# A change to a kernel

A Trainium2 kernel in raw Bass. Each change is traced through the code before it is run; then its result is given, and at the end why.

## The inputs

From the reference program:

~~~python
D_MODEL = 1024
BATCH = 1
SEQ = 512
DEPTH = 1
CHUNK = 64
N_MEM = 256
D_MIX = D_MODEL
D_RNN = D_MIX // 2
D_ATT = D_MIX - D_RNN
N_RNN_BLOCKS = 8
RNN_BLOCK = D_RNN // N_RNN_BLOCKS
CONV_WIDTH = 4
RG_LRU_C = 8.0
N_ATT_HEADS = 8
ATT_HEAD_DIM = D_ATT // N_ATT_HEADS
LEFT_CHUNKS = 8
BAND = (LEFT_CHUNKS + 1) * CHUNK
REL_CLIP = 128
N_XHEADS = 4
XHEAD_DIM = D_MODEL // N_XHEADS
N_GROUPS = 4
EXPERTS_PER_GROUP = 8
N_EXPERTS = N_GROUPS * EXPERTS_PER_GROUP
TOP_K = 2
D_EXPERT = D_MODEL // 2
MOE_BLOCK = 128
D_IN_PROJ = 2 * D_RNN + 3 * D_ATT
EPS = 1e-6
NEG_INF = -1e30
DEPTH_2 = 2
GRID_W = 64
D_MIX_2 = D_MODEL
GROUP_W = D_MIX_2 // 4
HEAD_DIM = 64
CONV_A_WIDTH = 31
GQA_HEADS = GROUP_W // HEAD_DIM
GQA_KV_HEADS = 2
CHUNK_2 = 128
SGU_GROUPS = GROUP_W // HEAD_DIM
SGU_GROUP_DIM = GROUP_W // SGU_GROUPS
MLA_HEADS = GROUP_W // HEAD_DIM
MLA_Q_LORA = 3 * D_MODEL // 16
MLA_KV_LORA = D_MODEL // 8
MLA_NOPE = 64
MLA_ROPE = 32
MLA_V = GROUP_W // MLA_HEADS
Q_BLOCK = 128
def setup_inputs(seed=0):
    out = dict(first_inputs(seed))
    for name, value in second_inputs(seed + 1).items():
        if name != "x":
            out[name + "_2"] = value
    return out
def setup_inputs(seed=0):
    import zlib
    import numpy as np
    out = dict(_drawn_inputs(seed))
    spreads = {}
    factors = {'rnn_ba': 5.763,
     'rnn_bx': 4.884,
     'gn_rnn_w': 2.887,
     'gn_att_w': 2.697,
     'ln2_w': 8.0,
     'mem_norm_w': 5.959,
     'router_group_b': 4.363,
     'router_expert_b': 5.729,
     'final_norm_w': 2.753,
     'conv_a_b_2': 8.0,
     'ln_a_g_2': 8.0,
     'ln_a_b_2': 8.0,
     'qk_norm_q_2': 8.0,
     'qk_norm_k_2': 8.0,
     'sgu_ln_g_2': 8.0,
     'sgu_ln_b_2': 8.0,
     'sgu_b_2': 8.0,
     'mla_q_norm_2': 8.0,
     'mla_kv_norm_2': 8.0,
     'ffn_conv_b_2': 6.622}
    for name, (base, spread) in spreads.items():
        noise = np.random.default_rng([zlib.crc32(name.encode()), seed]).standard_normal(out[name].shape)
        drawn = base * np.exp(spread * noise) if base else spread * noise
        out[name] = jnp.asarray(drawn.astype(out[name].dtype))
    for name, factor in factors.items():
        out[name] = (out[name] * factor).astype(out[name].dtype)
    return out
~~~

## The kernel

This version passes the check below. Parts that the changes do not touch are left out, as marked.

~~~python
from contextlib import ExitStack
import numpy as np
import concourse.bass as bass
from concourse import mybir
F32 = mybir.dt.float32
F32R = mybir.dt.float32r
U32 = mybir.dt.uint32
ALU = mybir.AluOpType
ACT = mybir.ActivationFunctionType
AX = mybir.AxisListType
P = 128
T = 512
TT = T // P
# ... lines 14 to 17 left out
HC = HALF // P
# ... lines 19 to 23 left out
GROUPS, EPG = 4, 8
EXPERTS = GROUPS * EPG
FE = 512
SLOT = 64
OVER = (2 * T - 1) // (SLOT + 1)
ABSENT = 2 * T
# ... lines 30 to 37 left out
FC = DFF // P
QL, KVL, ROPE = 192, 128, 32
HM = 96
ALPHA = float((2 * L2) ** 0.25)
# ... lines 42 to 58 left out
CONSTS = [("ident", P), ("ones", P), ("lower", P), ("pair", P), ("perm", P), ("perm32", P), ("desc", EPG), ("count", P), ("tok", 2 * TT)]
CK, NK = layout(CONSTS)
A_V, A_XK, A_XV, A_XQ = 16, 24, 32, 40
A_UNITS = (("w_in", 10), ("xk_w", 4), ("xv_w", 4), ("w_out", 4), ("xq_w", 4), ("xo_w", 4))
UA = sum(n for _, n in A_UNITS)
# ... lines 64 to 67 left out
    def do(self, ins):
        self.n += 1
        ins.then_inc(self.own, 1)
        self.last = (self.own, self.n)
        return self.last
    def tell(self, ins, sem, base=0):
        self.told[sem.name] = self.told.get(sem.name, 0) + 1
        ins.then_inc(sem, 1)
        self.last = (sem, base + self.told[sem.name])
        return self.last
    def wait(self, step=None):
        sem, n = step or self.last
        self.eng.wait_ge(sem, n)
def build(nc, A, out):
    with ExitStack() as ctx:
# ... lines 83 to 86 left out
        bank = [ctx.enter_context(nc.psum_tensor(f"bank{i}", [P, T], F32)) for i in range(8)]
        with ExitStack() as places:
# ... lines 89 to 92 left out
            SP = place("split_products", [P, FC, T])
# ... lines 94 to 99 left out
        S = sb("S", [P, FC, T])
# ... lines 101 to 103 left out
        X = sb("X", [P, DC, T])
# ... lines 105 to 110 left out
        stats = sb("stats", [P, 4, 32])
        small = sb("small", [P, 64])
# ... lines 113 to 118 left out
        ident = const("ident")
# ... lines 120 to 124 left out
        XR, XC, RG, IG, AD = (S[:, 4 * i:4 * i + 4, :] for i in range(5))
        MT = AUX[:, 0:4, :].rearrange("p a (b m) -> p (a b) m", m=MEM)
        MLO, MHI = (AUXR[:, 4 * i:4 * i + 4, :].rearrange("p a (b m) -> p (a b) m", m=MEM) for i in range(2))
        MSQ = S[:, 16:20, :].rearrange("p a (b m) -> p (a b) m", m=MEM)
        MSUM, MRSTD = S[:, 20, 0:MEM], S[:, 21, 0:MEM]
        LN1, HN = [S[:, c, :] for c in range(DC)], S[:, 8:16, :]
        BIAS = H[:, :, :]
        MIX, MIXL = AUXR[:, 0:8, :], [SP[:, c, :] for c in (16, 17, 18, 19, 4, 5, 6, 7)]
# ... lines 133 to 150 left out
        gatew = sb("gatew", [P, 2, HC, P])
# ... lines 152 to 156 left out
        def halves(j, t):
            return [(2 * j + i, slice(64 * i, 64 * i + 64), slice(t * P, (t + 1) * P)) for i in range(2)]
# ... lines 159 to 167 left out
        att_cfg.append(dict(pairs=pairs, depth=1, sems=att, dest=lambda c: S[:, 12 + c, :]))
        units = []
        QX = QKVG[:, 0:8, :]
        for h in range(XHEADS):
            for t in range(TT):
                units.append(dict(
                    scores=[(QX[:, 2 * h + c, t * P:(t + 1) * P], KM[:, 2 * h + c, :]) for c in range(2)],
                    keys=MEM, t=t, bias=None, pt=h % 2,
                    values=[(5 + c, slice(0, P), lambda kt, f=(2 * h + c) * P: VM[:, kt, f:f + P]) for c in range(2)],
                    out=[(2 * h, 5), (2 * h + 1, 6)] if t == TT - 1 else []))
        att_cfg.append(dict(units=units, sems=att, base=(HEADS * TT, HEADS // 2), dest=lambda c: XH[:, c, :], scale=float(D // XHEADS) ** -0.5))
        SS = S[:, 0:4, :]
        PT = S[:, 4:12, :].rearrange("p (a k) t -> p a k t", a=2)
# ... lines 181 to 185 left out
        route = sb("route", [P, 6, TT])
        nothing = sb("nothing", [P, 512])
# ... lines 188 to 190 left out
        idx_now = sb("idx_now", [P, 1], U32)
        rows_dram = nc.dram_tensor("rows_scratch", (T, D), F32).ap()
        HT = H[:, :, :].rearrange("p (t a) n -> p t (a n)", t=TT)
        XROW = S[:, 0:8, :].rearrange("p (t a) n -> p t (a n)", t=TT)
# ... lines 195 to 197 left out
        HR = S[:, 0:DC, :]
        RS2, RS2_SCORE, RS3 = (stats[:, 3, TT * i:TT * i + TT] for i in range(3))
        rt_at = [0]
        def rt(*dims):
            n = int(np.prod(dims))
            if rt_at[0] < T < rt_at[0] + n:
                rt_at[0] = T
            half, at = divmod(rt_at[0], T)
            assert half < 2 and at + n <= T
            rt_at[0] += n
            a = (S[:, 21, :], ext[:, 0:T])[half][:, at:at + n]
            if len(dims) == 1:
                return a
            names = "abcd"[:len(dims)]
            return a.rearrange(f"p ({' '.join(names)}) -> p {' '.join(names)}", **dict(zip(names, dims)))
        LG = nothing[:, 0:TT * NR].rearrange("p (t n) -> p t n", t=TT)
        hots = nothing[:, TT * NR:TT * NR + 2 * TT * EXPERTS].rearrange("p (w t n) -> p w t n", w=2, t=TT)
        hot_tok = S[:, 20, 0:2 * TT * EXPERTS].rearrange("p (w t n) -> p w t n", w=2, t=TT)
# ... lines 216 to 230 stand in the diff
        count_u = sb("count_u", [P, EXPERTS], U32)
        EWG = (QKVG[:, 8:16, :], MKV[:, :, :], ring[2][:, :, :])
        EWU = (AUX[:, :, :], ring[0][:, :, :], H[:, :, :])
        EWD = (QKVG[:, 0:8, :], ring[1][:, :, :], X[:, :, :])
        SETS = 3
        XSET, XBEFORE = EXPERTS % SETS, EXPERTS // SETS
        COMB = (0, 1, 3, 7)
        def as_f32(a):
            return a.bitcast(F32)
        s_rout = sem("router_landed")
        routed = sem("router_products")
        rows_turned, rows_laid, rows_stored = sem("rows_turned"), sem("rows_laid"), sem("rows_stored")
        r_exp, r_d, mask_done, slots_done = (sem(f"route_{n}") for n in ("exp", "dve", "mask", "slots"))
        counted_waits = sem("counted_waits")
        idx_laid = sem("lists_shifted")
        xb_landed = [sem(f"rows_gathered{i}") for i in range(2)]
        gu_landed, d_landed = ([sem(f"{n}_w_landed{s}") for s in range(SETS)] for n in ("gate_up", "down"))
        gu_used, dn_used = ([one, one, sem(f"{n}_w_used_last_set")] for n, one in ((n, sem(f"{n}_w_used")) for n in ("gate_up", "down")))
        x_turned, x_laid = sem("x_turned"), sem("x_laid")
        sg_done, pr_done = sem("silu_done"), sem("product_done")
        a_turned, a_laid, ys_laid = sem("a_turned"), sem("a_laid"), sem("y_laid")
        c_built, comb_done, acc_done = sem("combine_built"), sem("y_spread"), sem("y_added")
# ... lines 253 to 255 left out
        def wait_counted(eng, sem_, value):
            eng.wait_ge(sem_, value)
            eng.sem_inc(counted_waits, 1)
        def gate_up_read(b):
            s, u = b % SETS, b // SETS
            return (gu_used[s], u + 1) if s == XSET else (gu_used[s], 2 * u + s + 1)
        def down_read(b):
            s, u = b % SETS, b // SETS
            return (dn_used[s], u + 1) if s == XSET else (dn_used[s], 2 * u + s + 1)
        def extra_blocks(eng):
            return eng.value_load(table_u[0:1, 60:61], min_val=1, max_val=OVER)
        def moe_sync(sp):
            sp.wait_ge(wl_done, UA)
# ... lines 269 to 285 left out
            with sp.Fori(0, extra_blocks(sp)) as j:
                e = sp.value_load(table_u[0:1, bass.ds(j, 1)], min_val=0, max_val=EXPERTS - 1)
                wait_counted(sp, gu_used[XSET], j + XBEFORE)
                load_expert(sp, EWG[XSET], "expert_gate_w", e, gu_landed[XSET])
                load_expert(sp, EWU[XSET], "expert_up_w", e, gu_landed[XSET])
                wait_counted(sp, dn_used[XSET], j + XBEFORE)
                load_expert(sp, EWD[XSET], "expert_down_w", e, d_landed[XSET])
        def moe_gpsimd(pool, st):
            pool.dma_start(routw[:, :, :], A["router_w"].rearrange("(k p) n -> p k n", p=P)).then_inc(s_rout, 16)
# ... lines 295 to 306 stand in the diff
                    pool.wait_ge(x_turned, b - 1)
                gather(b % 2, idx[0:SLOT, b:b + 1])
            pool.wait_ge(idx_laid, 1)
            pool.wait_ge(x_turned, EXPERTS - 1)
            gather(0, idx_now[0:SLOT, 0:1])
            pool.wait_ge(slots_done, 1)
            with pool.Fori(0, extra_blocks(pool)) as j:
                wait_counted(pool, idx_laid, j * 3 + 4)
                gather(0, idx_now[0:SLOT, 0:1])
        def moe_tensor(pe):
            pe.wait_ge(res_free, 16)
            def rows(src, n):
# ... lines 319 to 321 left out
                for j in range(2):
                    for c in range(4):
                        mm = pe.transpose(bank[2 * (n % 2) + j][:, c * P:(c + 1) * P], src[:, 4 * j + c, t * P:(t + 1) * P], ident)
# ... lines 325 to 327 left out
            pe.wait_ge(mask_done, 1)
# ... lines 329 to 333 left out
            mm.then_inc(routed, 1)
            for t in range(TT):
                mm = pe.matmul(bank[7][:, 64:64 + EXPERTS], ones, M[:, t, :], start=(t == 0), stop=(t == TT - 1))
            def listed(out_, hot):
                for n in range(2 * TT):
                    mm = pe.matmul(out_, AT_RANK[:, n, :], hot(n), start=(n == 0), stop=(n == 2 * TT - 1))
# ... lines 340 to 350 stand in the diff
                    pe.matmul(bank[6][0:SLOT, :], XBT[i][:, k, :], EWU[s][:, k, :], start=(k == 0), stop=(k == DC - 1))
                    mm = pe.matmul(bank[6][SLOT:P, :], XBT[i][:, k, :], EWG[s][:, k, :], start=(k == 0), stop=(k == DC - 1))
                mm.then_inc(gu_used[s], 1)
            def turn_product():
                for c in range(HC):
                    mm = pe.transpose(bank[5][:, c * SLOT:(c + 1) * SLOT], SG[:, c * P:(c + 1) * P], ident[0:SLOT, 0:SLOT])
                mm.then_inc(a_turned, 1)
            def down(i, s, first):
                for k in range(HC):
                    for h in range(2):
                        half = h if first else 1 - h
                        mm = pe.matmul(bank[2][SLOT * half:SLOT * half + SLOT, :], AT[i][:, k, :], EWD[s][:, 2 * k + h, :], start=(k == 0), stop=(k == HC - 1))
# ... lines 363 to 374 stand in the diff
            def expert_down(b):
# ... lines 376 to 382 stand in the diff
            for b in range(EXPERTS):
                s = b % SETS
                pe.wait_ge(gu_landed[s], 32 * (b // SETS + 1))
                pe.wait_ge(x_laid, b + 1)
                if b:
# ... lines 388 to 402 stand in the diff
                if b:
# ... lines 404 to 410 stand in the diff
            pe.wait_ge(slots_done, 1)
            n_extra = extra_blocks(pe)
            with pe.Fori(0, n_extra) as j:
                wait_counted(pe, gu_landed[XSET], j * 32 + 32 * (XBEFORE + 1))
# ... lines 415 to 421 stand in the diff
                    spread(1, q)
# ... lines 423 to 434 stand in the diff
                spread(1, q)
            pe.wait_ge(y_out, 5)
            pe.wait_ge(y_root, 2)
            for c in range(DC):
                if c >= 4:
                    pe.wait_ge(in_ready, c - 3)
                for t in range(TT):
                    mm = pe.transpose(bank[4 + c % 4][:, t * P:(t + 1) * P], XL_ROWS[t][:, c * P:(c + 1) * P], ident)
# ... lines 443 to 445 left out
        def moe_vector(dve, st):
            def step(ins):
                st.do(ins)
                st.wait()
            dve.wait_ge(s_rout, 32)
            dve.wait_ge(a_rstd, 5)
            dve.wait_ge(routed, 1)
# ... lines 453 to 457 left out
            def first_of_max(vals, n, mx, tmp, hot):
                place = rt(TT, 1)
                step(dve.tensor_reduce(mx, vals, AX.X, ALU.max))
                step(dve.tensor_tensor(tmp, vals, mx.to_broadcast([P, TT, n]), ALU.is_equal))
                desc = konst[:, CK["desc"] + EPG - n:CK["desc"] + EPG]
                step(dve.tensor_tensor(tmp, tmp, desc[:, None, :].to_broadcast([P, TT, n]), ALU.mult))
                step(dve.tensor_reduce(place, tmp, AX.X, ALU.max))
                step(dve.tensor_tensor(hot, tmp, place.to_broadcast([P, TT, n]), ALU.is_equal))
            gmax, m1, g_hot, tmp4 = rt(TT, 1), rt(TT, 1), rt(TT, GROUPS), rt(TT, GROUPS)
            gd, m2 = act_exp
            big, esel, tmp8 = rt(TT, GROUPS, EPG), rt(TT, EPG), rt(TT, EPG)
            hot = [rt(TT, EPG) for w in range(2)]
            first_of_max(gl, GROUPS, gmax, tmp4, g_hot)
            step(dve.tensor_tensor(big, el, g_hot[:, :, :, None].to_broadcast([P, TT, GROUPS, EPG]), ALU.mult))
            step(dve.tensor_reduce(esel, big.rearrange("p t g e -> p t e g"), AX.X, ALU.add))
            first_of_max(esel, EPG, m1, tmp8, hot[0])
            step(dve.scalar_tensor_tensor(esel, hot[0], -3e38, esel, ALU.mult, ALU.add))
            first_of_max(esel, EPG, m2, tmp8, hot[1])
            for w in range(2):
                st.do(dve.tensor_tensor(hots[:, w, :, :].rearrange("p t (g e) -> p t g e", e=EPG), g_hot[:, :, :, None].to_broadcast([P, TT, GROUPS, EPG]),
                                        hot[w][:, :, None, :].to_broadcast([P, TT, GROUPS, EPG]), ALU.mult))
            st.wait()
            st.tell(dve.tensor_tensor(mask.rearrange("p t g e -> p t (g e)"), hots[:, 0, :, :], hots[:, 1, :, :], ALU.add), mask_done)
            st.tell(dve.tensor_tensor(gd, gl, gmax.to_broadcast([P, TT, GROUPS]), ALU.subtract), r_d)
            st.tell(dve.tensor_tensor(m2, m2, m1, ALU.subtract), r_d)
            flat_hots = hots.rearrange("p w t n -> p (w t) n")
            flat_tok = hot_tok.rearrange("p w t n -> p (w t) n")
            step(dve.tensor_tensor(flat_tok, flat_hots, const("tok", 2 * TT)[:, :, None].to_broadcast([P, 2 * TT, EXPERTS]), ALU.mult))
            dve.wait_ge(routed, 2)
            before = bank[6][:, 0:TT * EXPERTS].rearrange("p (t n) -> p t n", n=EXPERTS)
            step(dve.tensor_tensor(hot_rank, hots, before[:, None, :, :].to_broadcast([P, 2, TT, EXPERTS]), ALU.mult))
            rank = route[:, 2:4, :].rearrange("p w t -> p (w t)")
            flat_rank = hot_rank.rearrange("p w t n -> p (w t) n")
            step(dve.tensor_reduce(rank[:, :, None], flat_rank, AX.X, ALU.add))
# ... lines 492 to 497 stand in the diff
            step(dve.tensor_scalar(over_u, rest_u, 6, None, ALU.logical_shift_right))
            step(dve.tensor_scalar(rest_u, rest_u, SLOT - 1, None, ALU.bitwise_and))
            step(dve.tensor_copy(over_rank, over_u))
            step(dve.tensor_copy(rest, rest_u))
            dve.wait_ge(s_bias, 2)
# ... lines 503 to 508 stand in the diff
                st.do(dve.tensor_scalar(TOK[r, :], pair_tok, float(ABSENT), None, ALU.add))
            over, end, begin = (rt(EXPERTS) for i in range(3))
            step(dve.tensor_scalar(count_u[:, :], bank[7][:, 64:64 + EXPERTS], -1.0, 0.0, ALU.add, ALU.max))
# ... lines 512 to 514 left out
            step(dve.tensor_tensor(begin, end, over, ALU.subtract))
            cmp = S[0:1, 20, 0:OVER * EXPERTS].rearrange("p (b e) -> p b e", e=EXPERTS)
            blk = konst[0:1, CK["count"]:CK["count"] + OVER]
            step(dve.tensor_tensor(cmp, end[0:1, None, :].to_broadcast([1, OVER, EXPERTS]), blk[:, :, None].to_broadcast([1, OVER, EXPERTS]), ALU.is_le))
# ... lines 519 to 534 stand in the diff
                step(dve.tensor_reduce(start[:, :, None], flat_rank, AX.X, ALU.add))
                step(dve.tensor_tensor(start, start, over_rank, ALU.add))
                step(dve.scalar_tensor_tensor(start, over_rank, 0.5, start, ALU.is_gt, ALU.mult))
                from_one = const("count")[:, 1:17]
                step(dve.tensor_tensor(hot_more, from_one[:, None, :].to_broadcast([P, 2 * TT, 16]), start[:, :, None].to_broadcast([P, 2 * TT, 16]), ALU.is_equal))
# ... lines 540 to 601 stand in the diff
            wait_counted(dve, acc_done, n_extra * 8 + last_added)
            for t in range(TT):
                for q in (2 * t, 2 * t + 1):
                    wait_counted(dve, comb_done, n_extra * 8 + last_added + q + 1)
                    add_rows(q)
                wait_counted(dve, acc_done, n_extra * 8 + last_added + 2 * t + 2)
                st.tell(dve.tensor_tensor_reduce(Y2[t], XROW[:, t, :], FROW, 1.0, 0.0, ALU.mult, ALU.add, s2[:, t:t + 1]), y_sum)
            vt, ve = rt(TT), rt(TT)
# ... lines 610 to 615 left out
            step(dve.scalar_tensor_tensor(vt, s3, 1.0 / D, vt, ALU.mult, ALU.subtract))
# ... lines 617 to 623 left out
            unit_low(dve, st, UA + 1)
            for c in range(DC):
                dve.wait_ge(xh_done, c + 1)
                st.tell(dve.tensor_tensor(XI[:, c, :], X[:, c, :], as_f32(XH[:, c, :]), ALU.subtract), xl_done)
            layer_vector(dve, st)
        def moe_scalar(act, st):
# ... lines 630 to 636 left out
            for i in range(2):
                act.wait_ge(r_d, i + 1)
                a = act_exp[i]
                st.tell(act.activation(a, a, ACT.Exp), r_exp)
            for t in range(TT):
                act.wait_ge(rows_turned, TT + t + 1)
                for j in range(2):
                    st.tell(act.activation(XROW[:, t, j * 512:(j + 1) * 512], bank[2 * (t % 2) + j][:, :], ACT.Copy), rows_laid)
            def lay_x(i):
                act.activation(XBT[i], bank[4][:, :].rearrange("p (c s) -> p c s", s=SLOT), ACT.Copy).then_inc(x_laid, 1)
            def gate():
# ... lines 648 to 663 stand in the diff
                act.wait_ge(*gate_up_read(b))
                if b:
                    act.wait_ge(a_turned, b)
                gate()
                if b == EXPERTS - 1:
                    for g in range(UA, UA + 2):
                        act.dma_start(raw_half(g).rearrange("p k n -> p (k n)"), unit_source(g)).then_inc(half_landed[g % 2], 16)
                if b + 1 < EXPERTS:
                    act.wait_ge(x_turned, b + 2)
                    lay_x((b + 1) % 2)
                if b:
                    expert_y(b - 1)
                act.wait_ge(a_turned, b + 1)
                if b >= 2:
# ... lines 678 to 686 stand in the diff
                wait_counted(act, a_turned, j + EXPERTS)
                gate()
# ... lines 689 to 699 stand in the diff
                if t:
                    act.wait_ge(y_stat, 2 * t)
                act.wait_ge(y_sum, t + 1)
                st.tell(act.activation(JUNK[0], XROW[:, t, :], ACT.Square, accum_out=route[:, 2, t:t + 1]), y_stat)
                if t < TT - 1:
                    st.tell(act.activation(JUNK[1], Y2[t], ACT.Square, accum_out=route[:, 4, t:t + 1]), y_stat)
            s1, s2 = route[:, 2, :], route[:, 3, :]
# ... lines 707 to 712 left out
            for c in range(DC + 1):
                if c < DC:
                    act.wait_ge(y_back, c + 1)
                    st.tell(act.activation(X[:, c, :], bank[4 + c % 4][:, :], ACT.Identity, scale=col("lnin_g", c), bias=col("lnin_b", c)), in_ready)
                if c:
                    act.wait_ge(in_ready, c)
                    st.tell(act.activation(XH[:, c - 1, :], X[:, c - 1, :], ACT.Copy), xh_done)
# ... lines 720 to 725 left out
        r_conv, r_sgu = (gatew[:, i, :, :].rearrange("p a n -> p (a n)") for i in range(2))
# ... lines 727 to 734 left out
        KF, VF = S[:, 12:16, :], S[:, 16:18, :].rearrange("p a n -> p (a n)").rearrange("p (t n) -> p t n", t=TT)
        U, SV = S[:, 18:20, :], S[:, 20:22, :]
        SQ = S[:, 0:4, :]
        XI = SP[:, 4:12, :]
# ... lines 739 to 787 left out
        assert len(a_used) == UA
        def unit_used(g):
# ... lines 790 to 796 left out
            n = g - UA - l * NU - NF
# ... lines 798 to 820 left out
        def product_parts(c):
            if PARTS[1][0] <= c < PARTS[1][1]:
                i = c - PARTS[1][0]
                return SP[:, 16 + i, :], QP[:, 8 + i, :]
            i = c - (0 if c < PARTS[1][0] else PARTS[2][0])
            return SP[:, i, :], SP[:, 8 + i, :]
        l_pairs = []
        for place, j in enumerate((2, 3, 0, 1)):
            for t in range(TT):
# ... lines 830 to 835 left out
                l_pairs.append(dict(j=place, t=t, keys=T, scores=scores, values=values, bias=None, scale=float(64 if j < 2 else HM) ** -0.5))
        att_chunk = (6, 7, 2, 3)
        l_cfg = dict(pairs=l_pairs, depth=2, sems=latt, dest=lambda c: XH[:, att_chunk[c], :], low=True)
        def layer_sync(sp):
            sp.wait_ge(*down_read(EXPERTS - 2))
            sp.dma_start(FROW, A["final_row"].to_broadcast([P, D])).then_inc(s_const, 16)
            sp.wait_ge(y_sum, 1)
            sp.dma_start(AUX[:, 0:4, :], A["rotary"]).then_inc(s_tab, 16)
            for l in range(L2):
# ... lines 845 to 852 left out
                for g in range(4):
                    src = A["sgu_b"][l, g:g + 1, :]
                    sp.dma_start(sgb[64 * (g % 2):64 * (g % 2) + 64, g // 2, :], src.to_broadcast([64, P])).then_inc(s_small, 16)
                for g in range(UA + l * NU, UA + (l + 1) * NU):
                    if g >= UA + 2:
                        sp.wait_ge(wl_done, g - 1)
                        sp.dma_start(raw_half(g).rearrange("p k n -> p (k n)"), unit_source(g)).then_inc(half_landed[g % 2], 16)
            for c in range(0, DC, 2):
                sp.wait_ge(ln_ready, (2 * L2 - 1) * DC + c + 2)
                sp.dma_start(out.rearrange("(k p) t -> p k t", p=P)[:, c:c + 2, :], X[:, c:c + 2, :]).then_inc(s_out, 16)
            sp.wait_ge(s_out, 16 * DC // 2)
        def layer_gpsimd(pool, st):
            for l in range(L2):
# ... lines 866 to 872 left out
                pool.dma_start(KF[64:HM, :, :], KR[:, None, :].to_broadcast([HM - 64, 4, T])).then_inc(rope_landed, 16)
# ... lines 874 to 889 left out
        def layer_tensor(pe):
            pe.wait_ge(s_tab, 16)
            for l in range(L2):
# ... lines 893 to 906 left out
                def in_unit(a):
                    g = UA + l * NU + a
# ... lines 909 to 911 left out
                    if a == 0:
                        for k in range(DC):
                            pe.wait_ge(xl_done, 2 * l * DC + k + 1)
                            for i, acc in enumerate(accs):
                                mm = three(acc, w, slice(i * P, (i + 1) * P), k, XH[:, k, :], XI[:, k, :], k == 0, k == DC - 1)
                                if k == DC - 1:
                                    mm.then_inc(t_done, 1)
                    else:
                        for i, acc in enumerate(accs):
                            for k in range(DC):
                                mm = three(acc, w, slice(i * P, (i + 1) * P), k, XH[:, k, :], XI[:, k, :], k == 0, k == DC - 1)
# ... lines 923 to 960 left out
                for half, name in enumerate(("vf0", "vf1")):
                    acc = free_tile(name)
                    for t in range(2):
                        tok = slice((2 * half + t) * P, (2 * half + t + 1) * P)
                        mm = pe.matmul(acc[:, t * 256:(t + 1) * 256], CKV[:, tok], UKV[:, 256:512], start=True, stop=True)
# ... lines 966 to 979 left out
                for t in range(TT):
                    mm = pe.transpose(acc[:, t * P:(t + 1) * P], VTB[:, t * P:(t + 1) * P], ident)
                mm.then_inc(t_done, 1)
                for c in range(GC):
                    pe.wait_ge(ln_s["ready"], GC * l + c + 1)
                    acc = free_tile(f"svt{c}")
                    for t in range(TT):
                        mm = pe.transpose(acc[:, t * P:(t + 1) * P], SV[:, c, t * P:(t + 1) * P], ident)
# ... lines 988 to 1039 left out
                def layernorm(use, a, b, last_add):
# ... lines 1041 to 1044 left out
                    pe.matmul(acc[:, :], ones, X[:, DC - 1, :], start=False, stop=True).then_inc(ln_stat, 1)
# ... lines 1046 to 1093 left out
        def unit_high(act, st, g):
            ks, nc_ = k_chunks(g), unit_cols(g)
            act.wait_ge(half_landed[g % 2], 16 * (g // 2 + 1))
            if g >= 2:
                act.wait_ge(*unit_used(g - 2))
            st.tell(act.activation(WHL[g % 2][:, 0, 0:ks, 0:nc_], raw_half(g)[:, :, 0:nc_], ACT.Copy), wh_done)
# ... lines 1100 to 1105 left out
        def layer_vector(dve, st):
            low_in = lambda c: XI[:, c, :]
            low_ffn = lambda c: XL[:, c, :]
            def step(ins):
                st.do(ins)
                st.wait()
# ... lines 1112 to 1143 left out
            for l in range(L2):
# ... lines 1145 to 1250 left out
                added = {}
# ... lines 1252 to 1269 left out
                for n, (kind, a, b) in enumerate(ffn):
# ... lines 1271 to 1274 left out
                    for i in range(2):
                        if kind == "up":
                            convolve(a, 2 * b + i)
                        else:
# ... lines 1279 to 1284 left out
                            else:
                                st.wait(added[m])
# ... lines 1287 to 1298 left out
        def layer_scalar(act, st):
            def squares(use, m, added):
                if m >= 2:
                    act.wait_ge(sq_added, use * (DC - 2) + max(1, m - 2))
                act.wait_ge(r_free, added)
# ... lines 1304 to 1464 left out
        def _(sp):
            for i in range(4):
                sp.dma_start(X[:, 2 * i:2 * i + 2, :].rearrange("p a t -> p (a t)"), A["xT"][:, 2 * T * i:2 * T * (i + 1)]).then_inc(s_x[i], 16)
# ... lines 1468 to 1558 left out
        def dve_pairs(dve, st, cfg, l, inside=None, low=None):
# ... lines 1560 to 1592 left out
        def act_pairs(act, st, cfg, l, inside=None):
# ... lines 1594 to 1721 left out
        def _(pe):
            def split_unit(g, n0, done, free, count, n=T, before=None, order=tuple(range(DC)), together=False):
# ... lines 1724 to 1731 left out
                def product(i, k):
                    for q, (u, x) in enumerate(((0, hi(k)), (0, lo(k)), (1, hi(k)))):
                        mm = pe.matmul(accs[i][:, 0:n], w[:, u, k, i * P:(i + 1) * P], x, start=(k == order[0] and q == 0), stop=(k == order[-1] and q == 2))
                    return mm
# ... lines 1736 to 1746 left out
            def token_unit(g, n0, tt, hi, lo):
                pe.wait_ge(wl_done, g + 1)
                w = WHL[g % 2]
                for t in range(tt):
                    if n0 + t >= 4:
                        pe.wait_ge(tile_free, n0 + t - 3)
                    tok = slice(t * P, (t + 1) * P)
# ... lines 1754 to 1771 left out
            def gates(m):
# ... lines 1773 to 1777 left out
                for g in range(2):
                    pe.matmul(bank[GATE_BANKS[m % 2][g]][:, :], gatew[:, g, m, :], XC[:, m, :], start=True, stop=True).then_inc(gate_done, 1)
# ... lines 1780 to 1797 left out
            def memory_values(p):
                if p % 2 and p < 2 * DC:
# ... lines 1800 to 1803 left out
                    tok = slice((n % 2) * P, (n % 2 + 1) * P)
# ... lines 1805 to 1850 left out
            router(DC - 1).then_inc(routed, 1)
            moe_tensor(pe)
        @block.vector
        def _(dve):
# ... lines 1855 to 1859 left out
            def step(ins):
                st.do(ins)
                st.wait()
# ... lines 1863 to 1910 left out
            st.do(dve.tensor_tensor(sm(5), sm(1), sm(5), ALU.subtract)); st.wait()
# ... lines 1912 to 2249 left out
def kernel(**inputs):
# ... lines 2251 to 2256 left out
    for name, a in layouts(inputs).items():
        a = _np.ascontiguousarray(a)
        arrays[f"in_{name}"] = a
        A[name] = nc.dram_tensor(f"in_{name}", a.shape, _mybir.dt.from_np(a.dtype), kind="ExternalInput").ap()
# ... lines 2261 to 2264 left out
~~~

## The check

Each version is built for the chip and then run in the instruction-level simulator with its race detector on. The run must end, and the outputs must be finite and agree with the reference within bounds. A version can fail by a data race, a semaphore race, a deadlock, NaN or inf, wrong values, a read of memory that it has not written, or a refusal by the build. The simulator fills memory that was never written with NaN and refuses most reads of bytes that still belong to an earlier tile.

## Change 1, to the kernel above

~~~diff
--- before.py
+++ after.py
@@ -216,15 +216,16 @@
         hot_rank = S[:, 20, 2 * TT * EXPERTS:4 * TT * EXPERTS].rearrange("p (w t n) -> p w t n", w=2, t=TT)
         mask, act_exp = rt(TT, GROUPS, EPG), (rt(TT, GROUPS), rt(TT, 1))
         AT_RANK = gatew[:, :, :, :].rearrange("p a b n -> p (a b) n")
-        XB = [S[0:SLOT, 8 + 2 * i:10 + 2 * i, :].rearrange("p a n -> p (a n)") for i in range(2)]
-        YS = [S[:, 12 + 2 * i:14 + 2 * i, :].rearrange("p a n -> p (a n)") for i in range(2)]
-        CW = [gatew[:, i, :, :].rearrange("p a n -> p (a n)") for i in range(2)]
+        XB_ROWS = [slice(SLOT * i, SLOT * i + SLOT) for i in range(2)]
+        XB = [S[r, 8:10, :].rearrange("p a n -> p (a n)") for r in XB_ROWS]
+        YH, YL = (SP[:, 12 + 2 * i:14 + 2 * i, :].rearrange("p a n -> p (a n)") for i in range(2))
+        SPREAD = [SP[:, 10 + i, :] for i in range(2)]
         XBT = [S[:, 16 + i, :].rearrange("p (c s) -> p c s", s=SLOT) for i in range(2)]
         SG, IOTA = S[0:SLOT, 18, :], S[:, 19, :]
         AT = [rstd[:, 256 * i:256 * i + 256].rearrange("p (c s) -> p c s", s=SLOT) for i in range(2)]
-        TOK, WS = stats[:, 0, 0:EXPERTS // 2], stats[:, 1, 0:EXPERTS // 2]
+        TOK, WS = stats[:, 0, 0:EXPERTS // 2], stats[0:SLOT, 1, :]
         MORE = stats[:, 2, :].rearrange("p (w j) -> p w j", w=2)
-        SHIFT = small[:, 0:30].rearrange("p (w j) -> p w j", w=2)
+        SHIFT = small[:, 0:32].rearrange("p (w j) -> p w j", w=2)
         hot_more = S[:, 20, 256:384].rearrange("p (n j) -> p n j", j=16)
         tok_more = S[:, 20, 384:512].rearrange("p (n j) -> p n j", j=16)
         rank_u = sb("rank_u", [P, 2, 2 * TT], U32)
@@ -295,12 +296,11 @@
             pool.dma_start(routb[:, :], bass.AP(A["router_b"].tensor, 0, [[0, P], [1, NR]])).then_inc(s_rout, 16)
             pool.wait_ge(res_done, 16)
             st.tell(pool.iota(S[:, 12, :].bitcast(U32), [[1, T]], base=0, channel_multiplier=0), s_bias, 1)
-            for i in range(2):
-                st.do(pool.memset(XB[i], 0.0))
+            st.do(pool.memset(S[:, 8:10, :], 0.0))
             st.wait()
             def gather(i, index):
                 pool.indirect_dma_start(XB[i], None, rows_dram, bass.IndirectOffsetOnAxis(index, 0), bounds_check=T - 1, oob_is_err=False).then_inc(xb_landed[i], 16)
-            pool.wait_ge(mask_done, 3)
+            pool.wait_ge(mask_done, 4)
             pool.wait_ge(rows_stored, 16 * TT)
             for b in range(EXPERTS):
                 if b >= 2:
@@ -340,11 +340,13 @@
                 return mm
             pe.wait_ge(mask_done, 2)
             listed(bank[7][:, 0:EXPERTS], lambda n: hot_tok[:, n // TT, n % TT, :]).then_inc(routed, 1)
+            pe.wait_ge(mask_done, 3)
+            listed(bank[5][:, 0:EXPERTS], lambda n: hot_rank[:, n // TT, n % TT, :]).then_inc(routed, 1)
             for n in range(TT, 2 * TT):
                 rows(X, n)
             def turn_x(i):
                 for c in range(DC):
-                    mm = pe.transpose(bank[4][:, c * SLOT:(c + 1) * SLOT], XB[i][:, c * P:(c + 1) * P], ident[0:SLOT, 0:SLOT])
+                    mm = pe.transpose(bank[4][:, c * SLOT:(c + 1) * SLOT], XB[i][:, c * P:(c + 1) * P], ident[XB_ROWS[i], XB_ROWS[i]])
                 mm.then_inc(x_turned, 1)
             def gate_up(i, s):
                 for k in range(DC):
@@ -363,12 +365,13 @@
                 mm.then_inc(dn_used[s], 1)
             def spread(i, q):
                 t, h = divmod(q, 2)
-                pe.matmul(bank[COMB[q % 4]][:, :], CW[i][:, t * P:(t + 1) * P], YS[i][:, 512 * h:512 * h + 512], start=True, stop=True).then_inc(comb_done, 1)
-            def combine(i, part):
-                if part == 0:
-                    pe.wait_ge(ys_laid, 2 * i + 2)
-                    pe.wait_ge(c_built, i + 1)
-                for q in range(4 * part, 4 * part + 4):
+                for y in (YH, YL):
+                    mm = pe.matmul(bank[COMB[q % 4]][:, :], SPREAD[i][:, t * P:(t + 1) * P], y[:, 512 * h:512 * h + 512], start=(y is YH), stop=(y is YL))
+                mm.then_inc(comb_done, 1)
+            def combine(i):
+                pe.wait_ge(ys_laid, 4 * i + 4)
+                pe.wait_ge(c_built, i + 1)
+                for q in range(8):
                     if 8 * i + q >= 4:
                         pe.wait_ge(acc_done, 8 * i + q - 3)
                     spread(i % 2, q)
@@ -376,7 +379,7 @@
                 pe.wait_ge(a_laid, b + 1)
                 pe.wait_ge(d_landed[b % SETS], 16 * (b // SETS + 1))
                 if b:
-                    pe.wait_ge(ys_laid, b)
+                    pe.wait_ge(ys_laid, 2 * b)
                 down(b % 2, b % SETS, b % 2 == 0)
             pe.wait_ge(xb_landed[0], 16)
             turn_x(0)
@@ -388,15 +391,13 @@
                     pe.wait_ge(pr_done, b)
                 gate_up(b % 2, s)
                 if b == 0:
-                    pe.wait_ge(mask_done, 4)
-                    listed(bank[7][:, 0:EXPERTS], lambda n: hot_tok[:, n // TT, n % TT, :]).then_inc(routed, 1)
                     pe.wait_ge(rows_laid, 4 * TT)
                 if b == 1:
                     pe.wait_ge(mask_done, 5)
                     listed(bank[3][:, 0:16], lambda n: tok_more[:, n, :])
                     listed(bank[3][:, 16:32], lambda n: hot_more[:, n, :]).then_inc(routed, 1)
-                if b >= 3:
-                    combine((b - 3) // 2, (b - 3) % 2)
+                if b >= 3 and b % 2:
+                    combine((b - 3) // 2)
                 if b + 1 < EXPERTS:
                     pe.wait_ge(xb_landed[(b + 1) % 2], 16 * ((b + 1) // 2 + 1))
                     turn_x((b + 1) % 2)
@@ -404,7 +405,6 @@
                     expert_down(b - 1)
                 pe.wait_ge(pr_done, b + 1)
                 turn_product()
-            combine(EXPERTS // 2 - 2, 1)
             expert_down(EXPERTS - 1)
             pe.wait_ge(xb_landed[0], 16 * (EXPERTS // 2 + 1))
             turn_x(0)
@@ -415,7 +415,7 @@
                 wait_counted(pe, x_laid, j + EXPERTS + 1)
                 wait_counted(pe, pr_done, j + EXPERTS)
                 gate_up(0, XSET)
-                wait_counted(pe, ys_laid, j + EXPERTS)
+                wait_counted(pe, ys_laid, j * 2 + 2 * EXPERTS)
                 wait_counted(pe, c_built, j + EXPERTS // 2)
                 for q in range(8):
                     wait_counted(pe, acc_done, j * 8 + 8 * (EXPERTS // 2 - 1) + q - 3)
@@ -423,12 +423,12 @@
                 wait_counted(pe, pr_done, j + EXPERTS + 1)
                 wait_counted(pe, a_laid, j + EXPERTS)
                 turn_product()
-                wait_counted(pe, xb_landed[0], j * 16 + 16 * (EXPERTS // 2 + 2))
-                turn_x(0)
                 wait_counted(pe, a_laid, j + EXPERTS + 1)
                 wait_counted(pe, d_landed[XSET], j * 16 + 16 * (XBEFORE + 1))
                 down(0, XSET, True)
-            wait_counted(pe, ys_laid, n_extra + EXPERTS)
+                wait_counted(pe, xb_landed[0], j * 16 + 16 * (EXPERTS // 2 + 2))
+                turn_x(0)
+            wait_counted(pe, ys_laid, n_extra * 2 + 2 * EXPERTS)
             wait_counted(pe, c_built, n_extra + EXPERTS // 2)
             for q in range(8):
                 wait_counted(pe, acc_done, n_extra * 8 + 8 * (EXPERTS // 2 - 1) + q - 3)
@@ -492,6 +492,16 @@
             def at_rank(r):
                 return dve.tensor_tensor(AT_RANK, const("count")[:, None, :].to_broadcast([P, 2 * TT, P]), r[:, :, None].to_broadcast([P, 2 * TT, P]), ALU.is_equal)
             st.tell(at_rank(rank), mask_done)
+            dve.wait_ge(r_exp, 2)
+            gsum = rt(TT, 1)
+            w1, w2 = route[:, 0:1, :].rearrange("p o t -> p t o"), route[:, 1:2, :].rearrange("p o t -> p t o")
+            step(dve.tensor_reduce(gsum, gd, AX.X, ALU.add))
+            step(dve.tensor_scalar(m1, m2, 1.0, None, ALU.add))
+            step(dve.tensor_tensor(m1, m1, gsum, ALU.mult))
+            step(dve.reciprocal(w1, m1))
+            step(dve.tensor_tensor(w2, w1, m2, ALU.mult))
+            pair_w = route[:, 0:2, :].rearrange("p w t -> p (w t)")
+            st.tell(dve.tensor_tensor(flat_rank, flat_hots, pair_w[:, :, None].to_broadcast([P, 2 * TT, EXPERTS]), ALU.mult), mask_done)
             rest_u, over_u = rank_u[:, 0, :], rank_u[:, 1, :]
             rest, over_rank = rt(2 * TT), rt(2 * TT)
             step(dve.tensor_copy(rest_u, rank))
@@ -503,6 +513,8 @@
             st.do(dve.tensor_copy(IOTA, S[:, 12, :].bitcast(U32)))
             dve.wait_ge(routed, 3)
             st.tell(dve.tensor_scalar(idx[:, :], bank[7][:, 0:EXPERTS], float(ABSENT), None, ALU.add), mask_done)
+            dve.wait_ge(routed, 4)
+            st.do(dve.tensor_copy(WS, bank[5][0:SLOT, 0:EXPERTS]))
             for i in range(2):
                 r = slice(SLOT * i, SLOT * i + SLOT)
                 pair_tok = bank[7][r, 0:EXPERTS].rearrange("p (b i) -> p i b", i=2)[:, i, :]
@@ -519,16 +531,6 @@
             step(dve.tensor_reduce(table[0:1, 0:OVER, None], cmp, AX.X, ALU.add))
             step(dve.tensor_scalar(table_u[0:1, 0:OVER], table[0:1, 0:OVER], float(EXPERTS - 1), None, ALU.min))
             st.tell(dve.tensor_scalar(table_u[0:1, 60:61], end[0:1, EXPERTS - 1:EXPERTS], 1.0, None, ALU.max), slots_done)
-            dve.wait_ge(r_exp, 2)
-            gsum = rt(TT, 1)
-            w1, w2 = route[:, 0:1, :].rearrange("p o t -> p t o"), route[:, 1:2, :].rearrange("p o t -> p t o")
-            step(dve.tensor_reduce(gsum, gd, AX.X, ALU.add))
-            step(dve.tensor_scalar(m1, m2, 1.0, None, ALU.add))
-            step(dve.tensor_tensor(m1, m1, gsum, ALU.mult))
-            step(dve.reciprocal(w1, m1))
-            step(dve.tensor_tensor(w2, w1, m2, ALU.mult))
-            pair_w = route[:, 0:2, :].rearrange("p w t -> p (w t)")
-            st.tell(dve.tensor_tensor(flat_tok, flat_hots, pair_w[:, :, None].to_broadcast([P, 2 * TT, EXPERTS]), ALU.mult), mask_done)
             def further_blocks():
                 step(dve.tensor_tensor(flat_rank, flat_hots, begin[:, None, :].to_broadcast([P, 2 * TT, EXPERTS]), ALU.mult))
                 start = route[:, 4:6, :].rearrange("p w t -> p (w t)")
@@ -540,62 +542,70 @@
                 step(dve.tensor_tensor(tok_more, hot_more, const("tok", 2 * TT)[:, :, None].to_broadcast([P, 2 * TT, 16]), ALU.mult))
                 step(dve.tensor_tensor(hot_more, hot_more, pair_w[:, :, None].to_broadcast([P, 2 * TT, 16]), ALU.mult))
                 st.tell(at_rank(rest), mask_done)
-            def product():
-                return dve.tensor_tensor(SG, SG, bank[6][0:SLOT, :], ALU.mult).then_inc(pr_done, 1)
-            def build(i, tok, w):
-                return dve.tensor_scalar(CW[i], IOTA, tok, w, ALU.is_equal, ALU.mult).then_inc(c_built, 1)
+            def product(w):
+                return dve.scalar_tensor_tensor(SG, SG, w, bank[6][0:SLOT, :], ALU.mult, ALU.mult).then_inc(pr_done, 1)
+            def build(i, tok):
+                return dve.tensor_scalar(SPREAD[i], IOTA, tok, None, ALU.is_equal).then_inc(c_built, 1)
+            def y_low(p):
+                r, other = slice(SLOT * p, SLOT * p + SLOT), slice(SLOT * (1 - p), SLOT * (1 - p) + SLOT)
+                dve.tensor_tensor(YL[r, 0:512], bank[2][r, :], as_f32(YH[r, 0:512]), ALU.subtract)
+                return dve.tensor_tensor(YL[r, 512:1024], bank[2][other, :], as_f32(YH[r, 512:1024]), ALU.subtract).then_inc(ys_laid, 1)
+            def expert_y_low(b):
+                dve.wait_ge(ys_laid, 2 * b + 1)
+                y_low(b % 2)
             def add_rows(q):
                 t, h = divmod(q, 2)
                 x = XROW[:, t, h * 512:(h + 1) * 512]
                 return dve.tensor_tensor(x, x, bank[COMB[q % 4]][:, :], ALU.add).then_inc(acc_done, 1)
-            def added(i, part):
-                if part == 0 and i:
+            def added(i):
+                if i:
                     dve.wait_ge(acc_done, 8 * i)
-                for q in range(4 * part, 4 * part + 4):
+                for q in range(8):
                     dve.wait_ge(comb_done, 8 * i + q + 1)
                     add_rows(q)
             for b in range(EXPERTS):
                 dve.wait_ge(sg_done, b + 1)
-                product()
+                product(WS[:, b:b + 1])
                 if b == 0:
-                    dve.wait_ge(routed, 4)
-                    for i in range(2):
-                        r = slice(SLOT * i, SLOT * i + SLOT)
-                        st.do(dve.tensor_copy(WS[r, :], bank[7][r, 0:EXPERTS].rearrange("p (b i) -> p i b", i=2)[:, i, :]))
                     further_blocks()
                     dve.wait_ge(rows_laid, 4 * TT)
                 if b == 1:
                     dve.wait_ge(routed, 5)
+                    st.do(dve.memset(MORE[SLOT:P, 0, :], float(ABSENT)))
                     st.do(dve.memset(MORE[SLOT:P, 1, :], 0.0))
-                    st.do(dve.tensor_scalar(MORE[:, 0, :], bank[3][:, 0:16], float(ABSENT), None, ALU.add))
+                    st.do(dve.tensor_scalar(MORE[0:SLOT, 0, :], bank[3][0:SLOT, 0:16], float(ABSENT), None, ALU.add))
                     st.do(dve.tensor_copy(MORE[0:SLOT, 1, :], bank[3][0:SLOT, 16:32]))
                     st.wait()
                     dve.tensor_copy(idx_now[:, :], MORE[:, 0, 0:1]).then_inc(idx_laid, 1)
-                if b >= 3:
-                    added((b - 3) // 2, (b - 3) % 2)
+                if b >= 3 and b % 2:
+                    added((b - 3) // 2)
                 if b % 2:
                     i = b // 2
                     if i >= 2:
                         dve.wait_ge(comb_done, 8 * (i - 1))
-                    build(i % 2, TOK[:, i:i + 1], WS[:, i:i + 1])
-            added(EXPERTS // 2 - 2, 1)
+                    build(i % 2, TOK[:, i:i + 1])
+                if b:
+                    expert_y_low(b - 1)
+            expert_y_low(EXPERTS - 1)
             unit_low(dve, st, UA)
             n_extra = extra_blocks(dve)
             with dve.Fori(0, n_extra) as j:
+                wait_counted(dve, idx_laid, j * 3 + 1)
+                dve.tensor_copy(SHIFT, MORE).then_inc(idx_laid, 1)
+                wait_counted(dve, idx_laid, j * 3 + 2)
+                dve.tensor_copy(MORE[:, :, 0:15], SHIFT[:, :, 1:16]).then_inc(idx_laid, 1)
+                wait_counted(dve, x_turned, j + EXPERTS + 1)
+                dve.tensor_copy(idx_now[:, :], SHIFT[:, 0, 1:2]).then_inc(idx_laid, 1)
                 wait_counted(dve, sg_done, j + EXPERTS + 1)
-                product()
+                product(SHIFT[0:SLOT, 1, 0:1])
                 wait_counted(dve, acc_done, j * 8 + 8 * (EXPERTS // 2 - 1))
                 for q in range(8):
                     wait_counted(dve, comb_done, j * 8 + 8 * (EXPERTS // 2 - 1) + q + 1)
                     add_rows(q)
-                build(1, MORE[:, 0, 0:1], MORE[:, 1, 0:1])
+                build(1, SHIFT[:, 0, 0:1])
                 wait_counted(dve, c_built, j + EXPERTS // 2 + 1)
-                dve.tensor_copy(SHIFT, MORE[:, :, 1:16]).then_inc(idx_laid, 1)
-                wait_counted(dve, idx_laid, j * 3 + 2)
-                dve.tensor_copy(MORE[:, :, 0:15], SHIFT).then_inc(idx_laid, 1)
-                wait_counted(dve, idx_laid, j * 3 + 3)
-                wait_counted(dve, x_turned, j + EXPERTS + 1)
-                dve.tensor_copy(idx_now[:, :], MORE[:, 0, 0:1]).then_inc(idx_laid, 1)
+                wait_counted(dve, ys_laid, j * 2 + 2 * EXPERTS + 1)
+                y_low(0)
             s1, s2, s3, mean = (route[:, i, :] for i in range(2, 6))
             last_added = 8 * (EXPERTS // 2 - 1)
             dve.wait_ge(s_const, 48)
@@ -648,16 +658,15 @@
                 act.activation(SG, bank[6][SLOT:P, :], ACT.Silu).then_inc(sg_done, 1)
             def lay_product(i):
                 act.activation(AT[i], bank[5][:, 0:256].rearrange("p (c s) -> p c s", s=SLOT), ACT.Copy).then_inc(a_laid, 1)
-            def lay_y(i, p):
+            def lay_y(p):
                 r, other = slice(SLOT * p, SLOT * p + SLOT), slice(SLOT * (1 - p), SLOT * (1 - p) + SLOT)
-                act.activation(YS[i][r, 0:512], bank[2][r, :], ACT.Copy)
-                act.activation(YS[i][r, 512:1024], bank[2][other, :], ACT.Copy).then_inc(ys_laid, 1)
+                act.activation(YH[r, 0:512], bank[2][r, :], ACT.Copy)
+                act.activation(YH[r, 512:1024], bank[2][other, :], ACT.Copy).then_inc(ys_laid, 1)
             def expert_y(b):
                 act.wait_ge(*down_read(b))
-                i = b // 2
-                if i >= 2 and b % 2 == 0:
-                    act.wait_ge(comb_done, 8 * (i - 1))
-                lay_y(i % 2, b % 2)
+                if b >= 2 and b % 2 == 0:
+                    act.wait_ge(comb_done, 8 * (b // 2))
+                lay_y(b % 2)
             act.wait_ge(x_turned, 1)
             lay_x(0)
             for b in range(EXPERTS):
@@ -678,9 +687,9 @@
                     act.wait_ge(*down_read(b - 2))
                 lay_product(b % 2)
             expert_y(EXPERTS - 1)
-            unit_high(act, st, UA)
             act.wait_ge(x_turned, EXPERTS + 1)
             lay_x(0)
+            unit_high(act, st, UA)
             act.wait_ge(slots_done, 1)
             with act.Fori(0, extra_blocks(act)) as j:
                 wait_counted(act, gu_used[XSET], j + XBEFORE + 1)
@@ -689,11 +698,11 @@
                 wait_counted(act, a_turned, j + EXPERTS + 1)
                 wait_counted(act, dn_used[XSET], j + XBEFORE)
                 lay_product(0)
+                wait_counted(act, dn_used[XSET], j + XBEFORE + 1)
+                wait_counted(act, comb_done, j * 8 + 8 * (EXPERTS // 2))
+                lay_y(0)
                 wait_counted(act, x_turned, j + EXPERTS + 2)
                 lay_x(0)
-                wait_counted(act, dn_used[XSET], j + XBEFORE + 1)
-                wait_counted(act, comb_done, j * 8 + 8 * (EXPERTS // 2))
-                lay_y(1, 0)
             log_exp(act)
             unit_high(act, st, UA + 1)
             for t in range(TT):
~~~

### Trace

1. Diff, hunk by hunk.
 - Views: `XB` becomes two 64-row halves of `S[:, 8:10]`. `YS`/`CW` are replaced by `YH`, `YL` (SP chunks 12..15) and `SPREAD` (SP 10, 11). `WS` is `stats[0:SLOT, 1, :]`, `SHIFT` is 32 columns of `small`.
 - Pool: one memset over `S[:, 8:10]`, then `mask_done` 4.
 - PE start: a weight listing into bank 5 makes `routed` 4, and `turn_x` uses `ident[XB_ROWS[i], XB_ROWS[i]]`.
 - PE combine: two matmuls per `spread`, eight q's on odd b, `ys_laid` two per block.
 - PE extra loop: `turn_x(0)` moves after `down`.
 - DVE: weights are computed early into `hot_rank`; `product` takes w; `y_low` is new; the loop shifts MORE first.
 - ACT: `lay_y(p)` into YH; `lay_x` moves after `lay_y` in the loop and before `unit_high` outside it.

2. Routing counts. `mask_done` on DVE: mask 1, `at_rank(rank)` 2, weights 3, idx 4, `at_rank(rest)` 5. PE waits 2, 3, 5 and Pool waits 4 for idx. `routed`: 1 router, 2 the product in bank 6, 3 tokens, 4 weights, 5 further blocks. DVE waits 3, 4, 5. All agree.

3. Could the early weights wait for ever? They need `r_exp` 2. ACT does both exps after `r_d` 1 and 2, before waiting for `rows_turned` TT+1. PE stands at `pe.wait_ge(mask_done, 3)` before `rows(X, n)`, and the exps do not need those rows. ACT's first waits (lines 630 to 636) are left out. No cycle appears in print.

4. Is `hot_rank` overwritten while PE lists it? It is S chunk 20, columns 256..511. `cmp` covers partition 0, columns 0..479 (15*32), which overlaps. `dve.wait_ge(routed, 4)` precedes `cmp`. `further_blocks` writes `flat_rank` and AT_RANK later still. Before the weights, the rank reduction that read `hot_rank` was a `step`. Closed.

5. Scratch: `gsum` (4 words) now precedes `rest`, `over_rank`, `over`, `end`, `begin`. The visible sum before it is 148 + 40 + 128 + 32 + 32 + 64 + 12 = 456. Then gsum 460, the two rests 476, over 508, and end jumps to the second half at 512, as it would from 504. Any allocations in 453 to 457 are left out, but the second half has ample room.

6. Bank 5: PE writes columns 0..31, DVE reads rows 0..63 into WS, and the next write is `turn_product` at b=0, behind `pr_done` 1, a DVE increment after the copy. WS itself is followed by `step`s on the same counter before `product(WS[:, 0:1])`, so the scalar is not stale; the Trainium skill warns of exactly that read in its Vector engine page, and the later `st.wait` answers it.

7. Gather. XB[0] is partitions 0..63 and XB[1] 64..127 of the same chunks. The memset covers both, so skipped out-of-range rows stay finite. `gather(b % 2)` waits `x_turned` b-1, the turn of b-2. The transpose reads data and identity both at partition 64 for i=1, K=64, and writes 128 partitions of bank 4. The start partitions match.

8. Weights and tokens. Before, CW held w at matching tokens. Now SG is silu*w*up and SPREAD is 0/1. An empty slot has w=0 and token 1024, which equals no IOTA value. `scalar_tensor_tensor` has SG and w at partition 0 in SBUF and bank 6 rows 0..63: one PSUM tensor. Mathematically equal; YH plus YL keeps at least as many bits.

9. `y_low(p)`: for p=0 the second op reads bank 2 rows 64..127 and YH rows 0..63. Is that legal? Only one input is in PSUM. The different-quadrant rule in the Trainium skill's Vector engine page concerns two SBUF inputs, and there is one here. Output shift across partitions has its ACT counterpart in `lay_y`; a builder check on mixed starts cannot be seen.

10. `ys_laid` has two incrementers. ACT raises it to 2b+1, DVE waits 2b+1 and raises it to 2b+2. ACT's next increment waits `down_read(b+1)`, and PE's `expert_down(b+1)` waits 2b+2. The counts are chained, so no wait can be met by a different increment.
 - b=1: PE `expert_down(0)` without wait; ACT makes 1, DVE 2.
 - b=2: `expert_down(1)` waits 2; after it 4.
 - b=3: `combine(0)` waits 4 and `c_built` 1, both produced by DVE's iterations 2 and 1.

11. Single YH/YL: does block 2 overwrite before combine(0) is done? ACT `expert_y(2)` waits `comb_done` 8. PE issues combine(0) in iteration 3 before `expert_down(2)`, and DVE's `added(0)` runs in iteration 3 before `expert_y_low(2)`. Block 3's rows are behind block 2's. Middle, b=17: combine(7) waits 32, blocks 0..15 done; ACT's `expert_y(16)` waits 64 = 8*8. Last, b=31: combine(14) waits 60 and leaves `comb_done` 120; `expert_y(30)` waits 120. `expert_y(31)` needs none, since rows 64..127 were free with block 30. Neither order cycles: `gate_up(b)` precedes combine, so ACT's gate and DVE's product are free.

12. SPREAD: build i=2 at b=5 waits `comb_done` 8, combine(0). Build 15 at b=31 waits 112, combine(13). Bank 3: the listing at b=1 is read before DVE's `c_built` 1, which combine(0) waits for. Bank 2: DVE reads after ACT by `ys_laid`, and PE writes after both. No overlap on a bank.

13. Extra loop, j=0. DVE: `idx_laid` 1, SHIFT copy makes 2, MORE shift makes 3, `x_turned` 33, idx_now makes 4. Pool waits 4. idx_now takes SHIFT column 1, the next block, while product and build use column 0, the current block. PE: `x_laid` 33, gate_up, `ys_laid` 64, `c_built` 16, eight spreads, turn_product, down, then `xb_landed[0]` 288 = 16*18 (16 block gathers, one before the loop, one now). ACT: gate, lay_product, `dn_used`, `comb_done` 128, lay_y makes 65, then `x_turned` 34. DVE waits 65 and makes 66. j=1 asks 66, 34, 4: matched. j=14, the last possible: `idx_laid` waits 43, and PE afterwards waits 64+30. MORE uses columns 1..15 of SHIFT, in bounds.

14. Does SHIFT get overwritten early? Its readers are DVE's own; the build is waited by `c_built` before the next trip, and product stands before build in the strict FIFO of that engine. MORE rows 64..127 are set to 1024, so the old weight mask's job is kept: block 31's Y rows get spread 0 and are finite.

15. Is SP 10..15 free throughout? Printed SP users are MIXL (4..7, 16..19), XI (4..11, written by `unit_low`'s successor after the rows are turned) and layer products. The places of `Y2`, `JUNK`, `FROW` and `XL_ROWS` are left out. `Y2[0]` is written while later spreads still read YH/YL, so this would be a race if it lay there. No printed line places it there.

16. Types: YH, YL and SPREAD are all SP, so the two matmul operands agree; `as_f32(YH)` serves the subtraction. `small` has 64 columns, so SHIFT fits.

17. Weighing. No count, bank or overwrite fails on the printed lines. The riskiest new access is the single-buffered YH/YL, closed by ACT's `comb_done` wait of 8*(b//2) and the `ys_laid` chain. The remaining doubts are unseen tenants of SP 10..15 and the mixed start partitions in `y_low`. The forecast is a pass.

Verdict before the run: it passes the check (chance of passing: 77 in 100).

### Result

The version passed the check. It also gave the right result on a Trainium2 chip.

## Why change 1 passed

A near version failed with a data race:

~~~text
PsumBankConflict: PSUM bank conflict (core 0): DVE READ(bank7) and the earlier PE WRITE(bank7) both use PSUM bank 7, partitions 0-31, and nothing orders them: the earlier instruction is PE instruction #1981 and engine DVE is only synchronized with PE instructions through #1973.
Prior Instruction I-3252 :  PE Matmult out=[dt.float32@bank7_set+32:[[512, 128], [1, 32]]] in=[dt.float32@S_set+10720:[[11264, 128], [1, 32]], dt.float32@gatew_set+896:[[1024, 128], [1, 128]]] start_tensor_calc=False stop_tensor_calc=True tile_size=(128, 128) tile_position=(0, 0)  update:S[router_products]++1
[cut]
~~~

From that version to this one:

~~~diff
--- before.py
+++ after.py
@@ -342,5 +342,5 @@
             listed(bank[7][:, 0:EXPERTS], lambda n: hot_tok[:, n // TT, n % TT, :]).then_inc(routed, 1)
             pe.wait_ge(mask_done, 3)
-            listed(bank[7][:, EXPERTS:2 * EXPERTS], lambda n: hot_rank[:, n // TT, n % TT, :]).then_inc(routed, 1)
+            listed(bank[5][:, 0:EXPERTS], lambda n: hot_rank[:, n // TT, n % TT, :]).then_inc(routed, 1)
             for n in range(TT, 2 * TT):
                 rows(X, n)
@@ -515,5 +515,5 @@
             st.tell(dve.tensor_scalar(idx[:, :], bank[7][:, 0:EXPERTS], float(ABSENT), None, ALU.add), mask_done)
             dve.wait_ge(routed, 4)
-            st.do(dve.tensor_copy(WS, bank[7][0:SLOT, EXPERTS:2 * EXPERTS]))
+            st.do(dve.tensor_copy(WS, bank[5][0:SLOT, 0:EXPERTS]))
             for i in range(2):
                 r = slice(SLOT * i, SLOT * i + SLOT)
~~~

The printed risk that the near run exposes is PSUM bank sharing at the weight listing. PE issues it right after the token listing, gated only by `mask_done` 3. DVE raises that before it waits for `routed` 3, so PE can write weights while DVE reads tokens for `idx` from `bank[7][:, 0:EXPERTS]`.

In the near version the weights also went to bank 7, columns 32..63. The columns are disjoint, yet the message reports a bank conflict with the PE matmul at `bank7_set+32`. Its inputs, `S_set+10720` (20*512+480) and `gatew_set+896` (7*128), are the last `hot_rank` tile and the last `AT_RANK` slice, and it updates `router_products`: the increment to `routed` 4. DVE's read is likely the `idx` one, made after waiting for 3 only.

Here the listing writes `bank[5][:, 0:EXPERTS]`, and DVE waits `routed` 4 before copying it to `WS`. The next printed bank 5 write, `turn_product`, waits `pr_done` 1, behind that copy. The next printed bank 7 write is `spread` q=3 in `combine(0)`, behind `c_built` 1, which DVE raises after its bank 7 reads.

The rule: two engines on one bank and quadrant must be ordered whatever the columns. It comes from the Trainium skill's PSUM page, and the message agrees.

The trace in hindsight. The trace reached the pass with mostly sound reasons, but it missed the near fault's place. Step 6 closed bank 5 and step 12 covered banks 2 and 3. No step asked whether the weight listing could run beside DVE's bank 7 reads, or when bank 7 is next written.

The recount holds: 480 columns of `cmp`, 456 words of scratch, 288 for `xb_landed[0]`, 120 and 128 for `comb_done`.

Step 8's "keeps at least as many bits" was a guess; the result shows only agreement within the bounds. Step 15 rested on left-out placements of `Y2`, `JUNK`, `FROW` and `XL_ROWS`. The pass settles it for the simulated run, and settles step 9's doubt about mixed start partitions being accepted. The correct chip result is separate evidence.

To carry over. When a matmul group is moved earlier, list every read by another engine still open on its PSUM bank and the semaphore value that read waited for; disjoint columns of the same bank do not separate them.
